# A change to a kernel

A Trainium2 kernel in raw Bass. Each change is traced through the code before it is run; then its result is given, and at the end why.

## The inputs

From the reference program:

~~~python
D_MODEL = 1024
BATCH = 1
SEQ = 512
DEPTH = 1
DEC_BATCH = 8
DEC_SEQ = 4
PAST_LEN = 4096
PAGE_SIZE = 128
MIX_WIDTH = D_MODEL
HGRN_WIDTH = MIX_WIDTH // 2
HGRN_HEADS = 4
HGRN_HEAD_DIM = HGRN_WIDTH // HGRN_HEADS
HGRN_KEY_DIM = 128
HGRN_KEY_WIDTH = HGRN_HEADS * HGRN_KEY_DIM
CONV_DIM = MIX_WIDTH - HGRN_WIDTH
CONV_GROUPS = 8
CONV_K = 3
IN_SIZES = [HGRN_KEY_WIDTH, HGRN_KEY_WIDTH, HGRN_WIDTH, HGRN_WIDTH,
            CONV_DIM, CONV_DIM, CONV_DIM]
N_IN = sum(IN_SIZES)
N_EXPERTS = 16
N_EXPERT_GROUPS = 4
EXPERTS_PER_GROUP = N_EXPERTS // N_EXPERT_GROUPS
TOP_K = 2
EXPERT_FF = 512
CHUNK = 64
ALPHA = (2 * DEPTH) ** 0.25
BETA = (8 * DEPTH) ** -0.25
LN_EPS = 1e-5
RMS_EPS = 1e-6
kernel_name = "hgrn2_shortconv_parallel_moe_decoder_step"
_drawn_inputs = setup_inputs
def setup_inputs(seed: int = 0) -> dict:
    key = jax.random.key(seed)
    ks = jax.random.split(key, 20)
    nrm = jax.random.normal
    f32 = jnp.float32
    return {
        "x_prompt": nrm(ks[0], (BATCH, SEQ, D_MODEL), f32),
        "x_sample": nrm(ks[1], (DEC_BATCH, DEC_SEQ, D_MODEL), f32),
        "state_hgrn": 0.5 * nrm(ks[2], (DEPTH, DEC_BATCH, HGRN_HEADS, HGRN_KEY_DIM, HGRN_HEAD_DIM), f32),
        "state_conv": nrm(ks[3], (DEPTH, DEC_BATCH, CONV_K - 1, CONV_DIM), f32),
        "w_in": nrm(ks[4], (DEPTH, D_MODEL, N_IN), f32) * D_MODEL ** -0.5,
        "w_out": nrm(ks[5], (DEPTH, MIX_WIDTH, D_MODEL), f32) * (MIX_WIDTH ** -0.5 * BETA),
        "lower_bounds": nrm(ks[6], (DEPTH, HGRN_KEY_WIDTH), f32),
        "hgrn_norm_g": 1.0 + 0.02 * nrm(ks[7], (DEPTH, HGRN_WIDTH), f32),
        "conv_w": nrm(ks[8], (DEPTH, CONV_K, CONV_DIM), f32) * CONV_K ** -0.5,
        "conv_norm_g": 1.0 + 0.02 * nrm(ks[9], (DEPTH, CONV_DIM), f32),
        "ln1_g": 1.0 + 0.02 * nrm(ks[10], (DEPTH, D_MODEL), f32),
        "ln1_b": 0.02 * nrm(ks[11], (DEPTH, D_MODEL), f32),
        "ln2_g": 1.0 + 0.02 * nrm(ks[12], (DEPTH, D_MODEL), f32),
        "ln2_b": 0.02 * nrm(ks[13], (DEPTH, D_MODEL), f32),
        "w_router": nrm(ks[14], (D_MODEL, N_EXPERTS), f32) * D_MODEL ** -0.5,
        "router_bias": 0.01 * nrm(ks[15], (N_EXPERTS,), f32),
        "w_gate": nrm(ks[16], (DEPTH, N_EXPERTS, D_MODEL, EXPERT_FF), f32) * D_MODEL ** -0.5,
        "w_up": nrm(ks[17], (DEPTH, N_EXPERTS, D_MODEL, EXPERT_FF), f32) * D_MODEL ** -0.5,
        "w_down": nrm(ks[18], (DEPTH, N_EXPERTS, EXPERT_FF, D_MODEL), f32) * (EXPERT_FF ** -0.5 * BETA),
    }
def setup_inputs(seed=0):
    import zlib
    import numpy as np
    out = dict(_drawn_inputs(seed))
    spreads = {}
    factors = {'ln2_g': 8.329, 'ln2_b': 7.927, 'router_bias': 3.388, 'hgrn_norm_g': 4.1}
    for name, (base, spread) in spreads.items():
        noise = np.random.default_rng([zlib.crc32(name.encode()), seed]).standard_normal(out[name].shape)
        drawn = base * np.exp(spread * noise) if base else spread * noise
        out[name] = __import__('jax').numpy.asarray(drawn.astype(out[name].dtype))
    for name, factor in factors.items():
        out[name] = (out[name] * factor).astype(out[name].dtype)
    return out
~~~

## The kernel

This version passes the check below. Parts that the changes do not touch are left out, as marked.

~~~python
from contextlib import ExitStack
import numpy as np
import concourse.bass as bass
from concourse import mybir
F32 = mybir.dt.float32
F32R = mybir.dt.float32r
U8 = mybir.dt.uint8
I32 = mybir.dt.int32
BF16 = mybir.dt.bfloat16
U32 = mybir.dt.uint32
ALU = mybir.AluOpType
ACT = mybir.ActivationFunctionType
AX = mybir.AxisListType.X
P = 128
D = 1024
KT = D // P
SEQ, DB, DS = 512, 8, 4
NS = DB * DS
T = SEQ + NS
HT = T // 2
NTT = (T + P - 1) // P
H = 4
NC = SEQ // P
# ... lines 24 to 30 left out
E, TOPG, FF = 16, 4, 512
# ... lines 32 to 40 left out
def out_tiles():
    out = []
    for o, (kind, _) in enumerate(ORDER):
        out += [(kind, o, j) for j in range(NTT if kind in TOKEN_MAJOR else CW // P)]
    return out
TILES = out_tiles()
# ... lines 47 to 49 left out
C_ID, C_TRI, C_ONE, C_SEL, C_RST, C_SM = 0, 128, 256, 384, 416, 416 + T
C_QM = C_SM + 90
C_IO = C_QM + DB * NS
C_N = C_IO + P
SM_E16, SM_G4, SM_VAL, SM_SEQ, SM_TOK, SM_BLK = 0, 16, 20, 25, 33, 38
def constants():
# ... lines 56 to 62 left out
    t = np.arange(T)
    c[:, C_RST:C_RST + T] = np.where(t < SEQ, t % P != 0, (t - SEQ) % DS != 0)
# ... lines 65 to 70 left out
    s[:, SM_VAL:SM_VAL + NTT] = (np.arange(NTT)[None, :] * P + p[:, None]) < T
    s[:, SM_SEQ:SM_SEQ + DB] = (p[:, None] // DS) == np.arange(DB)[None, :]
    c[:, C_QM:C_QM + DB * NS] = (np.arange(NS)[None, :] // DS == np.arange(DB)[:, None]).reshape(1, -1)
# ... lines 74 to 79 left out
def build(nc, a):
    ctx = ExitStack()
# ... lines 82 to 87 stand in the diff
        FA = ctx.enter_context(nc.sbuf_tensor("FA", [P, FW], F32))
        RA = ctx.enter_context(nc.sbuf_tensor("RA", [P, 68 * 256], F32R))
# ... lines 90 to 93 left out
        bank = [ctx.enter_context(nc.psum_tensor(f"bank{i}", [P, 512], F32)) for i in range(8)]
        def fa(off, n):
            return FA[:, off:off + n]
# ... lines 97 to 100 left out
        reset = const[:, C_RST:C_RST + T]
# ... lines 102 to 106 left out
        s0_decay = fa(o_small + 88 + H * NC, DB * H)
        rt = fa(o_small + 136, 464)
        assert o_small + 600 <= 2048
        K = 256
# ... lines 111 to 116 stand in the diff
        sg = fa(A0 + NTT * 512, NTT * 512).rearrange("p (t n) -> p t n", t=NTT)
        Q0 = 68 * K
        heads = lambda off: fa(off, H * T).rearrange("p (h t) -> p h t", h=H)
        q, k, b = heads(Q0), heads(Q0 + H * T), heads(Q0 + 2 * H * T)
        Z0 = Q0 + 3 * H * T
        z = heads(Z0)
        yc = heads(Z0)
        E0 = Z0 + H * T
        ex = [heads(E0), heads(E0 + H * T)]
        AT0 = E0 + 2 * H * T
        att = fa(AT0, H * NC * P).rearrange("p (h c t) -> p h c t", h=H, c=NC)
        att_s = fa(AT0 + H * NC * P, H * NS).rearrange("p (h t) -> p h t", h=H)
        U0 = AT0 + H * NC * P + H * NS
        u = fa(U0, 4 * UW).rearrange("p (j t) -> p j t", j=4)
        sq = heads(U0)
        SQ0 = U0 + 4 * UW
        cb = fa(SQ0, 4 * 18).rearrange("p (j t) -> p j t", j=4)
        cb_out = fa(SQ0 + 72, 512)
        assert SQ0 + 72 + 512 <= FW, (SQ0 + 584, FW)
# ... lines 136 to 142 stand in the diff
        o_n = [fa(B0 + 1024, 512), fa(B0 + 1536, 512)]
        q_msk = fa(U0, H * DB * NS).rearrange("p (h b t) -> p h b t", h=H, b=DB)
        r_conv = fa(B0 + 1024, T)[0:8, :]
        xr = fa(E0, NTT * D).rearrange("p (t n) -> p t n", t=NTT)
        ln = fa(Q0, 4 * D).rearrange("p (i n) -> p i n", i=4)
        x1T = [fa(U0, 2 * D).rearrange("p (k t) -> p k t", k=KT),
               fa(B0, 2 * D).rearrange("p (k t) -> p k t", k=KT),
               fa(Z0 + 1024, KT * NS).rearrange("p (k t) -> p k t", k=KT)]
        def half(off, n):
            return fa(off, n // 2).bitcast(BF16)
        row_hot = half(B0, 2 * NTT * P).rearrange("p (s r) -> p s r", s=2 * NTT)
        off_blk = fa(B0 + 1024, 2 * NTT * NBLK).rearrange("p (s b) -> p s b", s=2 * NTT)
        in_blk = half(B0 + 1536, 2 * 2 * NTT * NBLK).rearrange("p (s i b) -> p s i b", s=2 * NTT, i=2)
        H0 = Z0 + 1024 + KT * NS
        tri_h, ones_h, iota_h, choice = half(H0, P), half(H0 + 64, P), half(H0 + 128, P), half(H0 + 192, NTT * E + E)
        row = half(H0 + 256, 2 * NTT)
# ... lines 159 to 164 stand in the diff
            fa(28 * K, NTT * D).rearrange("p (t n) -> p t n", t=NTT)
        split = [[RA[:, (8 * (2 * s + w)) * K:(8 * (2 * s + w) + 8) * K] for w in range(2)] for s in range(3)]
        xT = [RA[:, 32 * K + w * KT * T:32 * K + (w + 1) * KT * T].rearrange("p (k t) -> p k t", k=KT)
              for w in range(2)]
        xgT = [[RA[:, (48 + 8 * par + 4 * w) * K:(52 + 8 * par + 4 * w) * K].rearrange("p (k t) -> p k t", k=KT)
                for w in range(2)] for par in range(2)]
        hT = [RA[:, (64 + 2 * w) * K:(66 + 2 * w) * K].rearrange("p (k t) -> p k t", k=4) for w in range(2)]
# ... lines 172 to 184 left out
        s_cb, s_cbt, s_cbo, s_cbs = sem("conv_tail"), sem("conv_tail_t"), sem("conv_tail_out"), sem("conv_state_stored")
# ... lines 186 to 191 stand in the diff
                                             sem("conv_reciprocal"), sem("conv_scale_spread"))
# ... lines 193 to 197 left out
        s_xr, s_lnp, s_lnp2, s_wr = sem("residual_in"), sem("ln1_params_in"), sem("ln2_params_in"), sem("router_in")
# ... lines 199 to 208 left out
        m_t, m_th, m_tl = sem("moe_x_transposed"), sem("moe_xT_hi"), sem("moe_xT_lo")
        m_hi, m_lo, m_use = sem("moe_hi"), sem("moe_lo"), sem("moe_chunk_used")
# ... lines 211 to 219 left out
        act_tiles = [n for n, (kind, _, _) in enumerate(TILES) if kind not in BY_DVE]
        dve_tiles = [n for n, (kind, _, _) in enumerate(TILES) if kind in BY_DVE]
# ... lines 222 to 231 left out
        def tiles_of(o):
            return [n for n, t in enumerate(TILES) if t[1] == o]
# ... lines 234 to 236 left out
        def conv_pieces(h, pb, ps):
            us = u[:, h, 2 + SEQ:UW].rearrange("p (b t) -> p b t", b=DB)
            return [(u[:, h, 2:2 + HT], pb[:, 0:HT]), (u[:, h, 2 + HT:2 + SEQ], ps[:, 0:SEQ - HT]),
                    (us[:, :, 2:2 + DS], ps[:, SEQ - HT:HT].rearrange("p (b t) -> p b t", b=DB))]
        def x_bank(m):
            return (0, 1, 2, 3, 4, 5, 6, 7, 3, 4)[m]
        def x_place(m):
# ... lines 244 to 249 stand in the diff
            return split[s][w].rearrange("p (k n) -> p k n", k=KT)
        def tok(tt):
            return slice(tt * P, min((tt + 1) * P, T))
        NP_LEVELS = (LEVELS + 1) * H
        OV_ORDER = (0, 1, 4, 5, 2, 3)
        mv1 = rt[:, 8:8 + 2 * NTT].rearrange("p (t s) -> p t s", s=2)
        eps_rms, eps_ln = rt[:, 20:21], rt[:, 21:22]
        shift = rt[:, 128:128 + NTT]
        stats = rt[:, 24:24 + 12 * NTT].rearrange("p (t s) -> p t s", t=NTT)
        NE = NTT * E
        ra = lambda i: rt[:, 88 + i * NE:88 + (i + 1) * NE]
# ... lines 261 to 265 left out
        gw = rt[:, 408:418]
# ... lines 267 to 276 left out
        ss, root = rt[:, 88:88 + 4 * NTT], rt[:, 108:108 + 4 * NTT]
        def raw_place(n, i=0):
            return n % NRAW, 16 * (n // NRAW + 1) + 16 * (6 * RING // NRAW) * i
        def gate_count(bi):
            return 2 if isinstance(bi, int) and bi == 0 else 6 * bi + 0
        def up_count(bi):
            return 4 if isinstance(bi, int) and bi == 0 else 6 * bi + 4
        def down_count(bi):
            if isinstance(bi, int) and bi == E - 1:
# ... lines 286 to 289 left out
        def count_of(bi, j):
            if isinstance(bi, int) and bi == 0:
                return {0: 1, 1: 2, 4: 3, 5: 4}[j]
            if isinstance(bi, int) and bi == E:
# ... lines 294 to 318 left out
        def _(sp):
# ... lines 320 to 345 left out
            for c in range(2, NCH + NWO):
# ... lines 347 to 349 left out
                if c == NCH:
                    sp.wait_ge(s_fill, 16)
                    sp.dma_start(s0, a["state_hgrn"][0].rearrange("b h k v -> k b h v")).then_inc(s_s0, 16)
# ... lines 353 to 356 left out
            sp.dma_start(h_gain, a["hgrn_norm_g"].broadcast_to([P, 512])).then_inc(s_hg, 16)
# ... lines 358 to 364 left out
            for i, name in enumerate(("ln1_g", "ln1_b")):
                sp.dma_start(ln[:, i, :], a[name].broadcast_to([P, D])).then_inc(s_lnp, 16)
# ... lines 367 to 376 stand in the diff
                return w[c * 512:(c + 1) * 512, :].rearrange("(p t) n -> p (t n)", t=4)
            def d_src(e, c):
                w = a["w_down"][0][e] if isinstance(e, int) else a["w_down"][0][bass.ds(e, 1)].squeeze(0)
# ... lines 380 to 385 left out
            def moe_loads(bi, s, chunks=range(6)):
# ... lines 387 to 393 stand in the diff
            sp.wait_ge(s_lo, NCH + NWO - 2)
# ... lines 395 to 400 left out
            for tt in range(NTT):
                sp.wait_ge(s_x1, tt + 1)
# ... lines 403 to 408 stand in the diff
            load(7, source(3, 1, 0))
            moe_loads(2, 2, range(1, 6))
            with sp.Fori(0, (E - 4) // RING) as i:
                for s in range(3, 3 + RING):
# ... lines 413 to 421 stand in the diff
                        with sp.If(v < n_over):
                            e = sp.value_load(itab[0:1, bass.ds(v + 1, 1)], min_val=0, max_val=E - 1)
# ... lines 424 to 429 stand in the diff
                else:
# ... lines 431 to 437 left out
            sp.wait_ge(s_sto, 16)
            sp.wait_ge(s_stp, 16)
        @block.gpsimd
        def _(pool):
            nc.gpsimd.memset(fa(32 * K, D), 0.0).then_inc(s_zero, 1)
            pool.wait_ge(s_zero, 1)
            pool.wait_ge(s_xl, 2 * NTT)
            fill_src = fa(32 * K, D).unsqueeze(1).broadcast_to([P, NOV, D])
            pool.wait_ge(s_lo, 2)
            pool.dma_start(yg_dram[E * P:NBLK * P, :].rearrange("(b p) n -> p b n", p=P), fill_src).then_inc(s_fill, 16)
            def exponents(l):
                L, n = 1 << l, T if l < SLEVELS else SEQ
# ... lines 450 to 453 left out
                mb = mid.broadcast_to(list(bl.shape))
# ... lines 455 to 460 left out
            for (c0, c1, w) in ((0, SEQ, P), (SEQ, T, DS)):
                bv = b[:, :, c0:c1].rearrange("p h (c t) -> p h c t", t=w)
                dv = ex[0][:, :, c0:c1].rearrange("p h (c t) -> p h c t", t=w)
                last = nc.gpsimd.tensor_tensor(dv, bv[:, :, :, w - 1:w].broadcast_to(list(bv.shape)), bv, ALU.subtract)
# ... lines 465 to 467 left out
            seq_cols = const[:, C_QM:C_QM + DB * NS].rearrange("p (b t) -> p b t", b=DB)
            for h in range(H):
                last = nc.gpsimd.tensor_tensor(q_msk[:, h], q[:, h, SEQ:T].unsqueeze(1).broadcast_to([P, DB, NS]), seq_cols, ALU.mult)
            last.then_inc(s_qm, 1)
            pool.wait_ge(s_hg, 16)
            for o in (NCH - 2, NCH - 1):
                half = slice((o % 2) * CW, (o % 2) * CW + CW)
                pool.wait_ge(s_eva, act_tiles.index(tiles_of(o)[-1]) + 1)
                nc.gpsimd.tensor_tensor(sg[:, 0:4, half], sg[:, 0:4, half],
                                        h_gain[:, half].unsqueeze(1).broadcast_to([P, 4, CW]), ALU.mult)
# ... lines 478 to 491 stand in the diff
                    out=xg[par], out_offset=None, in_=x1_dram,
# ... lines 493 to 499 stand in the diff
            y_slot = yg_dram.rearrange("(b p) n -> b p n", p=P)
# ... lines 501 to 504 left out
            def step(bi, par):
                pool.wait_ge(m_t, bi)
# ... lines 507 to 513 left out
            for par in range(2):
                pool.wait_ge(m_st[par], 16 * (E // 2))
# ... lines 516 to 521 stand in the diff
                        gather(E + v, v % 2)
                        store(E + v, v % 2)
                        pool.wait_ge(m_st[v % 2], 16 * (E // 2) + 16 * (v // 2 + 1))
            for tt in range(NTT):
                rows = NS if tt == NTT - 1 else P
                for n, dst in enumerate((y_a, y_b)):
# ... lines 528 to 530 left out
            for tt in range(NTT - 1):
                pool.wait_ge(s_fs, tt + 1)
                nc.gpsimd.tensor_tensor(xr[:, tt, :], xr[:, tt, :], ln[:, 3, :], ALU.add).then_inc(s_yp, 1)
# ... lines 534 to 536 left out
        def _(act):
# ... lines 538 to 542 left out
            def x_hi_front(hf):
                for tt in range(NTT):
# ... lines 545 to 548 left out
                    nc.scalar.activation(xT[0][:, 4 * hf:4 * hf + 4, tok(tt)], src, ACT.Copy).then_inc(s_xh, 1)
            x_hi_front(0)
            act.wait_ge(s_w0, 16)
            nc.scalar.activation(split[0][0][:, 0:1024], raw[0][:, 0:1024], ACT.Copy).then_inc(s_h0, 1)
            x_hi_front(1)
            def hi(o):
# ... lines 555 to 560 left out
                nc.scalar.activation(split[o % 2][0][:, cs], raw[o % 3][:, cs], ACT.Copy).then_inc(s_hi, 1)
            def evacuate(o):
                for n in tiles_of(o):
                    kind, _, j = TILES[n]
                    if kind in BY_DVE:
# ... lines 566 to 590 left out
            for o in range(NCH + 1):
                if o >= 2:
                    evacuate(o - 2)
                if o == 2:
                    act.wait_ge(s_pt, 1)
                    nc.scalar.activation(params[:, 0:84], bank[7][:, 0:84], ACT.Copy).then_inc(s_pp, 1)
# ... lines 597 to 606 left out
                if o == 9:
                    act.wait_ge(s_selt, 1)
                    act.wait_ge(s_b, H)
                    nc.scalar.activation(const[0:8, C_RST:C_RST + 4 * P], bank[7][0:8, :], ACT.Copy).then_inc(s_sel, 1)
                if o == NCH - 1:
# ... lines 612 to 618 left out
                    nc.scalar.activation(cb_out[0:18, :], bank[7][0:18, :], ACT.Copy).then_inc(s_cbo, 1)
# ... lines 620 to 625 left out
            for j in range(4):
                act.wait_ge(s_cf, 2 * j + 2)
                nc.scalar.activation(xT[0][:, 4 + j, :], yc[:, j, :], ACT.Copy).then_inc(s_ch, 1)
# ... lines 629 to 636 left out
            def o_hi(i):
# ... lines 638 to 640 left out
                nc.scalar.activation(xT[0][:, 0:4, tok(tt)], o_bank(tt)[:, 0:4 * rows].rearrange("p (h t) -> p h t", h=H),
                                     ACT.Copy).then_inc(s_oh_, 1)
# ... lines 643 to 655 left out
            def normalise(tt):
                act.wait_ge(s_var, tt + 1)
                nc.scalar.activation(rt[:, tt:tt + 1], mv1[:, tt, 1:2], ACT.Sqrt, bias=eps_ln).then_inc(s_std, 1)
            def copy_x1T(tt):
                n = P if tt < 4 else NS
                for hf in range(2):
                    m = 2 * tt + hf
                    act.wait_ge(s_1t, m + 1)
                    nc.scalar.activation(x1T[tt // 2][:, 4 * hf:4 * hf + 4, (tt % 2) * P:(tt % 2) * P + n],
                                         x1t_bank(m)[:, 0:4 * n].rearrange("p (k t) -> p k t", k=4), ACT.Copy).then_inc(s_1c, 1)
# ... lines 666 to 672 left out
            nc.scalar.activation(rt[:, 440:441], eps_ln, ACT.Exp)
            for tt in range(3, NTT):
# ... lines 675 to 683 stand in the diff
                f = slot_free_count(bi, j)
                if f is not None:
                    act.wait_ge(m_use, f)
                nc.scalar.activation(split[split_slot(bi, j)][0], raw[place], ACT.Copy).then_inc(m_hi, 1)
            def x_hi(bi, par):
                for c in range(2):
                    act.wait_ge(m_t, bi + 1)
                    nc.scalar.activation(xgT[par][0][:, 4 * c:4 * c + 4, :], bank[c][:, :].rearrange("p (k t) -> p k t", k=4),
                                         ACT.Copy).then_inc(m_th, 1)
            def h_hi(bi):
                act.wait_ge(m_ht, bi + 1)
                nc.scalar.activation(hT[0][:, :, :], bank[4][:, :].rearrange("p (k t) -> p k t", k=4),
# ... lines 696 to 702 stand in the diff
                act.wait_ge(m_use, down_count(bi))
                if not (isinstance(bi, int) and bi < 2):
                    act.wait_ge(m_st[par], store_count(bi, par))
                nc.scalar.activation(ysb[par][:, 0:512], bank[5][:, :], ACT.Copy).then_inc(m_ya, 1)
            def step(bi, par, s=None, i=0):
                first, last = isinstance(bi, int) and bi == 0, isinstance(bi, int) and bi == E - 1
# ... lines 709 to 741 left out
            with act.If(0 < n_over):
                with act.Fori(0, NOV // RING) as i:
                    for r in range(RING):
                        v, par = RING * i + r, r % 2
                        with act.If(v < n_over):
                            x_hi(E + v, par)
                            for s in range(6):
# ... lines 749 to 753 left out
                                nc.scalar.activation(split[s % 3][0], raw[place], ACT.Copy).then_inc(m_hi, 1)
# ... lines 755 to 760 left out
                            nc.scalar.activation(ysb[par][:, 0:512], bank[5][:, :], ACT.Copy).then_inc(m_ya, 1)
            nc.scalar.activation(shift[:, 0:1], eps_ln, ACT.Sqrt)
            for tt in range(NTT):
# ... lines 764 to 767 left out
                if tt < NTT - 1:
                    act.wait_ge(s_fr, tt + 1)
                    nc.scalar.activation(xr[:, tt, :], xr[:, tt, :], ACT.Copy, scale=rt[:, tt:tt + 1]).then_inc(s_fs, 1)
        @block.vector
        def _(dve):
            tt_, ts_, stt = nc.vector.tensor_tensor, nc.vector.tensor_scalar, nc.vector.scalar_tensor_tensor
# ... lines 774 to 798 left out
            def evacuate(o):
                for n in tiles_of(o):
                    kind, _, j = TILES[n]
# ... lines 802 to 827 left out
                    else:
                        tt_(yc[:, h, 0:HT], yc[:, h, 0:HT], pb[:, 0:HT], ALU.mult)
                        tt_(yc[:, h, HT:T], yc[:, h, HT:T], ps[:, 0:HT], ALU.mult).then_inc(s_evd, 1)
# ... lines 831 to 838 left out
            def take_pairs(li):
                for h in range(H):
# ... lines 841 to 843 left out
                    if li == 0:
                        tt_(att[:, h, :, :], src, ident.unsqueeze(1).broadcast_to([P, NC, P]), ALU.mult).then_inc(s_pc, 1)
# ... lines 846 to 848 left out
                if li <= SLEVELS:
                    src = bank[7][0:NS, 0:H * NS].rearrange("p (h t) -> p h t", h=H)
                    if li == 0:
                        tt_(att_s[0:NS], src, ident[0:NS, 0:NS].unsqueeze(1).broadcast_to([NS, H, NS]), ALU.mult).then_inc(s_ps, 1)
# ... lines 853 to 857 left out
            for o_ in range(NCH + 1):
# ... lines 859 to 868 left out
                if o_ == 3:
                    dve.wait_ge(s_eva, 4)
                    stt(ex[0][:, :, :], z[:, :, :], -1.0, z[:, :, :], ALU.mult, ALU.max).then_inc(s_abs, 1)
                if o_ == 4:
                    dve.wait_ge(s_lnf, 1)
                    link(stt(z[:, :, :], z[:, :, :], 0.0, ex[0][:, :, :], ALU.min, ALU.subtract))
                    for h in range(H):
                        nc.vector.tensor_tensor_scan(b[:, h, :], reset, z[:, h, :], 0.0, ALU.mult, ALU.add).then_inc(s_b, 1)
# ... lines 877 to 881 left out
                if o_ == NCH - 1:
# ... lines 883 to 892 left out
                    nc.vector.tensor_copy(k_tok_s[0:NS], bank[4][0:NS, :].rearrange("p (h k) -> p h k", h=H)).then_inc(s_ktc, 1)
# ... lines 894 to 900 left out
            for c in range(NC):
# ... lines 902 to 905 left out
                else:
                    dve.wait_ge(s_st, c)
                    for h in range(H):
                        last = stt(state[:, c, h, :], state[:, c - 1, h, :], p_decay[:, h, c:c + 1], pb[:, h * P:(h + 1) * P],
                                   ALU.mult, ALU.add)
# ... lines 911 to 920 left out
            for i, tt in enumerate(range(NTT)):
# ... lines 922 to 925 left out
                nc.vector.tensor_reduce(ss[0:rows, 4 * i:4 * i + 4], o_sq[i % 2][0:rows, :].rearrange("p (h v) -> p h v", h=H),
                                        AX, ALU.add).then_inc(s_red, 1)
# ... lines 928 to 936 left out
                tt_(p3, p3, rr.unsqueeze(2).broadcast_to([rows, H, P]), ALU.mult).then_inc(s_on, 1)
# ... lines 938 to 940 left out
            def ln_gain(tt):
                dve.wait_ge(s_var, tt + 1)
                stt(xr[:, tt, :], xr[:, tt, :], mv1[:, tt, 0:1], ln[:, 0, :], ALU.subtract, ALU.mult).then_inc(s_xgn, 1)
            def ln_out(tt):
                dve.wait_ge(s_std, tt + 1)
                link(nc.vector.reciprocal(rt[:, tt:tt + 1], rt[:, tt:tt + 1]))
                dve.wait_ge(s_xgn, tt + 1)
                stt(xr[:, tt, :], xr[:, tt, :], rt[:, tt:tt + 1], ln[:, 1, :], ALU.mult, ALU.add).then_inc(s_x1, 1)
            def add_mix(half, tt):
# ... lines 950 to 954 left out
                stt(dst, dst, ALPHA, w_bank(half, tt)[0:rows, :], ALU.mult, ALU.add).then_inc(s_wc, 1)
# ... lines 956 to 969 stand in the diff
            nc.vector.tensor_copy(iota_h, const[:, C_IO:C_IO + P])
            nc.vector.memset(choice[:, 4 * E:NE + E], 0.0)
            for tt in range(NTT):
# ... lines 973 to 980 stand in the diff
                add_mix(1, tt)
# ... lines 982 to 985 left out
            bias_b = rt[:, 448:464].unsqueeze(1).broadcast_to([P, NTT, E])
# ... lines 987 to 992 left out
            prod = fa(B0 + 1024, 2 * NE)
            slot_f, tf, blk = rb(584, 2 * NTT), rb(600, 16), rb(616, 2 * NTT)
            bc = lambda v, n: v.unsqueeze(2).broadcast_to([P, v.shape[1], n])
# ... lines 996 to 1001 left out
            tt_(t3(r_l)[:, 0:4], bank[6][:, 0:4 * E].rearrange("p (t e) -> p t e", e=E), bias_b[:, 0:4], ALU.add)
            link(tt_(r_l[0:NS, 4 * E:NE], bank[6][0:NS, 4 * E:NE], rt[0:NS, 448:464], ALU.add))
# ... lines 1004 to 1007 left out
            tt_(pv[:, :, 0:2], p4[:, :, 0:2], p4[:, :, 2:4], ALU.add)
            tt_(pv[:, :, 2:4], p4[:, :, 0:4:2], p4[:, :, 1:4:2], ALU.add)
            tt_(pv[:, :, 4:5], p4[:, :, 0:1], p4[:, :, 3:4], ALU.add)
            link(tt_(pv[:, :, 5:6], p4[:, :, 1:2], p4[:, :, 2:3], ALU.add))
# ... lines 1012 to 1014 left out
            def first_max(out, vals, mxv, order, n):
                link(tt_(out, vals, bc(mxv, n), ALU.is_equal))
                link(tt_(out, out, order.unsqueeze(1).broadcast_to([P, NTT, n]), ALU.mult))
# ... lines 1018 to 1020 left out
            gmask = g1.unsqueeze(2).broadcast_to([P, NTT * TOPG, TOPG])
# ... lines 1022 to 1029 left out
            tt_(choice[0:NS, 4 * E:NE], r_o1[0:NS, 4 * E:NE], r_o2[0:NS, 4 * E:NE], ALU.add).then_inc(s_oh, 1)
# ... lines 1031 to 1057 left out
            for n in range(2):
# ... lines 1059 to 1061 left out
                tt_(row_hot[:, sl], iota_h.unsqueeze(1).broadcast_to([P, NTT, P]),
                    row[:, sl].unsqueeze(2).broadcast_to([P, NTT, P]), ALU.is_equal).then_inc(s_hot, 1)
# ... lines 1064 to 1074 left out
            def first_lo(n):
                dve.wait_ge(m_hi, n + 1)
                sl = split[split_slot(0, (0, 1, 4)[n])]
                tt_(sl[1], raw[n], f(sl[0]), ALU.subtract).then_inc(m_lo, 1)
            def mlo(bi, j, s=None, i=0):
# ... lines 1080 to 1082 left out
                tt_(sl[1], raw[place], f(sl[0]), ALU.subtract).then_inc(m_lo, 1)
# ... lines 1084 to 1092 left out
            def y_half(bi, par):
# ... lines 1094 to 1096 left out
                nc.vector.tensor_copy(ysb[par][:, 512:D], bank[6][:, :]).then_inc(m_yd, 1)
# ... lines 1098 to 1144 left out
            with dve.If(0 < n_over):
                with dve.Fori(0, NOV // RING) as i:
                    for r in range(RING):
                        v, par = RING * i + r, r % 2
                        with dve.If(v < n_over):
                            x_lo(E + v, par)
                            for s in range(6):
# ... lines 1152 to 1154 left out
                                tt_(split[s % 3][1], raw[raw_place(6 * E + 6 * r + s)[0]], f(split[s % 3][0]), ALU.subtract).then_inc(m_lo, 1)
# ... lines 1156 to 1158 left out
                                    dve.wait_ge(m_sg, E + v + 1)
                                    tt_(hbuf, silu_g, bank[3][:, :], ALU.mult).then_inc(m_h, 1)
# ... lines 1161 to 1172 stand in the diff
                sums = [bank[i][0:rows, :] for i in sum_banks(tt)]
                out = xr[0:rows, tt, :]
# ... lines 1175 to 1181 left out
                for g in range(2):
                    last = stt(out[:, 512 * g:512 * g + 512], sums[g], mv1[0:rows, tt, 0:1],
                               ln[0:rows, 2, 512 * g:512 * g + 512], ALU.subtract, ALU.mult)
# ... lines 1185 to 1187 left out
                nc.vector.reciprocal(rt[0:rows, tt:tt + 1], rt[0:rows, tt:tt + 1]).then_inc(s_fr, 1)
            dve.wait_ge(s_fr, NTT)
            stt(out, out, rt[0:rows, tt:tt + 1], ln[0:rows, 3, :], ALU.mult, ALU.add).then_inc(s_y1, 1)
        @block.tensor
        def _(pe):
            mm, tr = nc.tensor.matmul, nc.tensor.transpose
# ... lines 1194 to 1229 left out
            def project(o):
                pe.wait_ge(s_lo, o + 1)
                wh, wl = chunk_weights(o % 2, 0), chunk_weights(o % 2, 1)
                for n in tiles_of(o):
                    kind, _, j = TILES[n]
# ... lines 1235 to 1330 left out
            def prompt_o(c):
# ... lines 1332 to 1334 left out
                for h in range(H):
                    vh = slice(h * P, (h + 1) * P)
                    last = mm(bank[c][:, vh], att[:, h, c, :], v_tok[:, c, vh], start=True, stop=(c == 0))
                    if c:
                        last = mm(bank[c][:, vh], q[:, h, cols], state[:, c - 1, h, :], start=False, stop=True)
# ... lines 1340 to 1358 left out
            for h in range(H):
                vh = slice(h * P, (h + 1) * P)
                mm(bank[6][0:NS, vh], att_s[0:NS, h, :], v_tok[0:NS, 4, vh], start=True, stop=False)
                for bi in range(DB):
                    last = mm(bank[6][0:NS, vh], q_msk[:, h, bi, :], s0[:, bi, h, :], start=False, stop=(bi == DB - 1))
# ... lines 1364 to 1367 left out
            def mix(half, conv, tt):
# ... lines 1369 to 1372 left out
                for kt in range(4):
                    for i, (x_, w_) in enumerate(((0, wh), (0, wl), (1, wh))):
                        last = mm(w_bank(half, tt)[0:rows, :], xT[x_][:, k0 + kt, tok(tt)], w_[:, kt, :],
                                  start=(conv and kt == 0 and i == 0), stop=(not conv and kt == 3 and i == 2))
                last.then_inc(s_w, 1)
# ... lines 1378 to 1386 stand in the diff
            mix(0, True, 0)
# ... lines 1388 to 1394 left out
            mix(0, True, 4)
# ... lines 1396 to 1403 stand in the diff
                for kt in range(KT):
                    last = mm(bank[6][0:rows, tt * E:(tt + 1) * E], x1T[tt // 2][:, kt, c0:c0 + rows], wr[:, kt, :],
# ... lines 1406 to 1419 left out
            def last_mix(n):
                conv, tt = LAST_UNITS[n]
                if tt:
                    pe.wait_ge(s_wc, tt)
# ... lines 1424 to 1430 stand in the diff
            last_mix(6)
# ... lines 1432 to 1435 left out
            last_mix(9)
            for tt in range(2, NTT):
# ... lines 1438 to 1454 stand in the diff
                    rows, i = P if tt < 4 else NS, n * NTT + tt
                    for w in range(2):
                        last = mm(bank[5][:, 0:NBLK], row_hot[0:rows, i, :], in_blk[0:rows, i, w, :],
                                  start=(i == 0 and w == 0), stop=(i == 2 * NTT - 1 and w == 1))
            last.then_inc(s_tab, 1)
            def x_turn(bi, par):
                pe.wait_ge(m_xg[par], 8 * (bi - par) + 16)
                if not (isinstance(bi, int) and bi == 0):
# ... lines 1463 to 1466 left out
                last.then_inc(m_t, 1)
            def gate_up(out, par, slot, c, wait):
                pe.wait_ge(m_lo, wait)
                w = [split[slot][i].rearrange("p (t n) -> p t n", t=4) for i in range(2)]
                for t in range(4):
                    kt = 4 * c + t
                    for i, (x_, w_) in enumerate(((0, 0), (0, 1), (1, 0))):
                        last = mm(out[:, :], xgT[par][x_][:, kt, :], w[w_][:, t, :],
                                  start=(kt == 0 and i == 0), stop=(kt == KT - 1 and i == 2))
                last.then_inc(m_use, 1)
            def down(slot, c, wait):
                pe.wait_ge(m_lo, wait)
                w = [split[slot][i].rearrange("p (t n) -> p t n", t=2) for i in range(2)]
                for t in range(2):
                    kt = 2 * c + t
                    for i, (x_, w_) in enumerate(((0, 0), (0, 1), (1, 0))):
                        for g in range(2):
                            last = mm(bank[5 + g][:, :], hT[x_][:, kt, :], w[w_][:, t, 512 * g:512 * g + 512],
                                      start=(kt == 0 and i == 0), stop=(kt == 3 and i == 2))
                last.then_inc(m_use, 1)
            def h_turn(bi):
                pe.wait_ge(m_h, bi + 1)
                if not (isinstance(bi, int) and bi == 0):
# ... lines 1490 to 1494 left out
            def down_ready(bi):
                pe.wait_ge(m_hl, bi + 1)
                if not (isinstance(bi, int) and bi == 0):
                    pe.wait_ge(m_ya, bi)
                    pe.wait_ge(m_yd, bi)
            def step(bi, par):
                first, last = isinstance(bi, int) and bi == 0, isinstance(bi, int) and bi == E - 1
# ... lines 1502 to 1512 left out
                if not last:
# ... lines 1514 to 1520 stand in the diff
            step(2, 0)
# ... lines 1522 to 1550 left out
            def weigh(tt, d, src, first, last):
                rows = P if tt < 4 else NS
                for g, i in enumerate(sum_banks(tt)):
                    ins = mm(bank[i][0:rows, :], diag[0:rows, d, 0:rows], src[0:rows, tt, 512 * g:512 * g + 512],
# ... lines 1555 to 1589 left out
~~~

## The check

Each version is built for the chip and then run in the instruction-level simulator with its race detector on. The run must end, and the outputs must be finite and agree with the reference within bounds. A version can fail by a data race, a semaphore race, a deadlock, NaN or inf, wrong values, a read of memory that it has not written, or a refusal by the build. The simulator fills memory that was never written with NaN and refuses most reads of bytes that still belong to an earlier tile. The race detector takes semaphore waits and drains, with what follows from them, as order. Queue order serves between TensorE's matmuls and transposes, except in the row-tile case below; on another engine it does not order a compute instruction's write after an earlier compute instruction's read, whatever the distance. It also counts as data races, when nothing orders them, two engines on one PSUM bank and 32-partition quadrant, reads included; two matmuls from different row tiles of one tiling mode into one bank and quadrant; and two Pool instructions in which different Q7 cores both read or both write the same 16 partitions, the cores being counted from each operand's start partition. A wait on an engine's compute instruction covers its earlier compute instructions. Most reads of SBUF or PSUM bytes last written under another tensor's name are refused, padding included.

## Change 1, to the kernel above

~~~diff
--- before.py
+++ after.py
@@ -82,6 +82,7 @@
     def sem(name):
         return ctx.enter_context(nc.semaphore(name))
     with ctx:
+        su_dram = nc.dram_tensor("sample_updates", (H, P, DB * P), F32, kind="Internal").ap()
         x1_dram = nc.dram_tensor("x1_by_token", (T, D), F32, kind="Internal").ap()
         yg_dram = nc.dram_tensor("y_by_slot", (NBLK * P, D), F32, kind="Internal").ap()
         FW = 35472
@@ -111,6 +112,7 @@
         raw = [fa(8 * K + 2048 * i, 2048) for i in range(6)]
         raw += [fa(68 * K, 2048), fa(68 * K + 2 * H * T, 2048)]
         s0 = fa(32 * K, 4096).rearrange("p (b h v) -> p b h v", b=DB, h=H)
+        s0_end = fa(48 * K, 4096).rearrange("p (b h v) -> p b h v", b=DB, h=H)
         A0 = 48 * K
         xn = fa(A0, NTT * D).rearrange("p (t n) -> p t n", t=NTT)
         v_tok = fa(A0, NTT * 512).rearrange("p (t n) -> p t n", t=NTT)
@@ -136,7 +138,8 @@
         k_tok = fa(E0 + H * T, H * NC * P).rearrange("p (h c k) -> p h c k", h=H, c=NC)
         state = fa(E0, NC * H * P).rearrange("p (c h v) -> p c h v", c=NC, h=H)
         k_tok_s = fa(Q0 + H * T, 512).rearrange("p (h k) -> p h k", h=H)
-        v_msk = fa(Q0 + H * T + 512, DB * P).rearrange("p (b v) -> p b v", b=DB)
+        v_msk = [fa(off, DB * P).rearrange("p (b v) -> p b v", b=DB)
+                 for off in (Q0 + H * T + 512, AT0 + NTT * D - 2 * H * T)]
         h_gain = fa(Q0 + H * T + 1536, 512)
         B0 = Q0 + 2 * H * T
         o_sq = [fa(B0, 512), fa(B0 + 512, 512)]
@@ -159,6 +162,8 @@
         xg = [fa(56 * K, D), fa(60 * K, D)]
         wr = fa(Z0, KT * E).rearrange("p (k e) -> p k e", k=KT)
         silu_g, hbuf = fa(64 * K, 512), fa(66 * K, 512)
+        su_out = [fa(off, DB * P) for off in (U0, U0 + DB * P, 64 * K, 60 * K)]
+        su_end = [fa(off, DB * P).rearrange("p (b v) -> p b v", b=DB) for off in (Q0, Q0 + DB * P, B0, B0 + DB * P)]
         ysb = [fa(U0, D), fa(U0 + D, D)]
         diag = fa(Z0, (1 + 2 * NTT) * P).rearrange("p (i r) -> p i r", i=1 + 2 * NTT)
         y_a, y_b = fa(8 * K, NTT * D).rearrange("p (t n) -> p t n", t=NTT), \
@@ -186,6 +191,8 @@
         s_kt, s_ktc = sem("k_transposed"), sem("k_token_major")
         s_su, s_st, s_o, s_oc = sem("state_update"), sem("state_ready"), sem("o_made"), sem("o_copied")
         s_vm, s_sus, s_s0n, s_sto = sem("v_masked"), sem("sample_update"), sem("sample_state"), sem("sample_states_stored")
+        s_sue, s_sud, s_end, s_ovd = (sem("sample_update_copied"), sem("sample_update_stored"), sem("states_and_updates_in"),
+                                      sem("overflow_done"))
         s_stp = sem("prompt_state_stored")
         s_selt, s_sel = sem("groups_transposed"), sem("groups_t_ready")
         s_csq, s_cms, s_crt, s_crc, s_cbc = (sem("conv_squares"), sem("conv_mean_square"), sem("conv_root"),
@@ -244,6 +251,8 @@
             n = P if m % NTT < 4 else NS
             c0 = P if m == 2 * NTT - 1 else 0
             return bank[x_bank(m)][:, c0:c0 + 4 * n]
+        def update_bank(n):
+            return bank[(0, 1, 2, 3, 7, 0, 1, 2)[n]]
         def sum_banks(tt):
             return ((0, 1), (2, 3), (4, 7), (5, 6), (0, 1))[tt]
         def chunk_weights(s, w):
@@ -367,10 +376,6 @@
             sp.wait_ge(s_cl, 4)
             sp.dma_start(wr, a["w_router"].rearrange("(k p) e -> p k e", p=P)).then_inc(s_wr, 16)
             sp.dma_start(rt[:, 448:464], a["router_bias"].unsqueeze(0).broadcast_to([P, E])).then_inc(s_wr, 16)
-            sp.wait_ge(s_s0n, 2 * H)
-            sp.dma_start(a["out_hgrn_sample"][0].rearrange("b h k v -> k b h v"), s0).then_inc(s_sto, 16)
-            for i, name in ((2, "ln2_g"), (3, "ln2_b")):
-                sp.dma_start(ln[:, i, :], a[name].broadcast_to([P, D])).then_inc(s_lnp2, 16)
             w_gu = [a["w_gate"][0], a["w_up"][0]]
             def gu_src(which, e, c):
                 w = w_gu[which][e] if isinstance(e, int) else w_gu[which][bass.ds(e, 1)].squeeze(0)
@@ -387,7 +392,6 @@
                 for j in chunks:
                     sp.wait_ge(m_lo, count_of(bi, j) - NRAW)
                     load(count_of(s, j) - 1, source(j, bi, bi - 1))
-            sp.wait_ge(s_sto, 16)
             load(3, source(5, 0, None))
             load(4, source(0, 1, 0))
             load(5, source(1, 1, 0))
@@ -403,6 +407,11 @@
                 rows = P if tt < 4 else NS
                 sp.dma_start(x1_dram[tt * P:tt * P + rows, :], xr[0:rows, tt, :]).then_inc(s_x1s, 16)
             load(6, source(2, 1, 0))
+            for h in range(H):
+                sp.wait_ge(s_sue, 2 * h + 2)
+                sp.dma_start(su_dram[h], su_out[h]).then_inc(s_sud, 16)
+            for i, name in ((2, "ln2_g"), (3, "ln2_b")):
+                sp.dma_start(ln[:, i, :], a[name].broadcast_to([P, D])).then_inc(s_lnp2, 16)
             moe_loads(1, 1, (4, 5))
             moe_loads(2, 2, (0,))
             sp.wait_ge(m_t, 1)
@@ -413,9 +422,24 @@
                     moe_loads(RING * i + s, s)
             moe_loads(E - 1, E - 1)
             moe_loads(E, E, (2, 3))
+            def states_again():
+                sp.dma_start(s0_end, a["state_hgrn"][0].rearrange("b h k v -> k b h v")).then_inc(s_end, 16)
+            def updates_again(h):
+                sp.dma_start(su_end[h].rearrange("p b v -> p (b v)"), su_dram[h]).then_inc(s_end, 16)
+            sp.wait_ge(s_sud, 16 * H)
+            sp.wait_ge(m_lo, 6 * E - 2)
+            sp.wait_ge(m_t, E)
+            states_again()
+            sp.wait_ge(m_lo, 6 * E - 1)
+            updates_again(0)
+            updates_again(1)
+            sp.wait_ge(m_lo, 6 * E)
+            updates_again(2)
+            updates_again(3)
             sp.wait_ge(s_slot, 3)
             n_over = sp.value_load(itab[0:1, 0:1], min_val=0, max_val=NOV)
             with sp.If(0 < n_over):
+                sp.wait_ge(s_end, 16 * (H + 1))
                 with sp.Fori(0, NOV // RING) as i:
                     for r in range(RING):
                         v = RING * i + r
@@ -424,6 +448,12 @@
                             for o, j in enumerate(OV_ORDER):
                                 sp.wait_ge(m_lo, 6 * E + 6 * v + o + 1 - NRAW)
                                 load(6 * E + 6 * r + o, source(j, e, e))
+                sp.wait_ge(s_ovd, 1)
+                states_again()
+                for h in range(H):
+                    updates_again(h)
+            sp.wait_ge(s_s0n, H)
+            sp.dma_start(a["out_hgrn_sample"][0].rearrange("b h k v -> k b h v"), s0_end).then_inc(s_sto, 16)
             for tt in range(NTT):
                 if tt < NTT - 1:
                     sp.wait_ge(s_yp, tt + 1)
@@ -478,14 +508,15 @@
                 nc.gpsimd.tensor_tensor(sg[0:NS, 4, half], sg[0:NS, 4, half], h_gain[0:NS, half], ALU.mult).then_inc(s_sg, 1)
             seq_mask = small[0:NS, SM_SEQ:SM_SEQ + DB].unsqueeze(2).broadcast_to([NS, DB, P])
             def mask_values(h):
-                nc.gpsimd.tensor_tensor(v_msk[0:NS], v_tok[0:NS, 4, h * P:(h + 1) * P].unsqueeze(1).broadcast_to([NS, DB, P]),
+                nc.gpsimd.tensor_tensor(v_msk[h % 2][0:NS], v_tok[0:NS, 4, h * P:(h + 1) * P].unsqueeze(1).broadcast_to([NS, DB, P]),
                                         seq_mask, ALU.mult).then_inc(s_vm, 1)
             mask_values(0)
             pool.wait_ge(s_stp, 16)
             pool.wait_ge(s_o, NTT)
             nc.gpsimd.memset(xr[:, 4, :], 0.0).then_inc(s_xr0, 1)
-            for h in range(1, H):
-                pool.wait_ge(s_sus, 2 * h)
+            mask_values(1)
+            for h in range(2, H):
+                pool.wait_ge(s_sus, 2 * (h - 1))
                 mask_values(h)
             def gather(bi, par):
                 pool.indirect_dma_start(
@@ -493,7 +524,9 @@
                     in_offset=bass.IndirectOffsetOnAxis(ap=ids[:, bi:bi + 1].bitcast(U32), axis=0)).then_inc(m_xg[par], 16)
             pool.wait_ge(s_x1s, 16 * NTT)
             pool.wait_ge(s_ids, 1)
+            pool.wait_ge(s_vm, H)
             gather(0, 0)
+            pool.wait_ge(s_sud, 16 * H)
             gather(1, 1)
             pool.wait_ge(m_t, 1)
             gather(2, 0)
@@ -516,6 +549,7 @@
             pool.wait_ge(s_slot, 3)
             n_over = pool.value_load(itab[0:1, 0:1], min_val=0, max_val=NOV)
             with pool.If(0 < n_over):
+                pool.wait_ge(s_end, 16 * (H + 1))
                 for v in range(NOV):
                     with pool.If(v < n_over):
                         pool.wait_ge(m_t, E + v)
@@ -675,9 +709,20 @@
                 copy_x1T(tt)
             act.wait_ge(s_rl, 1)
             nc.scalar.activation(r_p, r_l, ACT.Exp).then_inc(s_re, 1)
-            for n, j in enumerate((0, 1, 4)):
+            def copy_update(n):
+                act.wait_ge(s_sus, n + 1)
+                nc.scalar.activation(su_out[n // 2][:, 512 * (n % 2):512 * (n % 2) + 512], update_bank(n)[:, :],
+                                     ACT.Copy).then_inc(s_sue, 1)
+            def first_hi(n, j):
                 act.wait_ge(m_raw[n], 16)
                 nc.scalar.activation(split[split_slot(0, j)][0], raw[n], ACT.Copy).then_inc(m_hi, 1)
+            for n in range(4):
+                copy_update(n)
+            first_hi(0, 0)
+            first_hi(1, 1)
+            for n in range(4, 2 * H):
+                copy_update(n)
+            first_hi(2, 4)
             def mhi(bi, j, s=None, i=0):
                 place, loaded = raw_place(count_of(bi if s is None else s, j) - 1, i)
                 act.wait_ge(m_raw[place], loaded)
@@ -696,7 +741,9 @@
                                      ACT.Copy).then_inc(m_hh, 1)
             def silu(bi):
                 act.wait_ge(m_use, gate_count(bi))
-                if not (isinstance(bi, int) and bi == 0):
+                if isinstance(bi, int) and bi == 0:
+                    act.wait_ge(s_sud, 16 * H)
+                else:
                     act.wait_ge(m_h, bi)
                 nc.scalar.activation(silu_g, bank[2][:, :], ACT.Silu).then_inc(m_sg, 1)
             def y_half(bi, par):
@@ -956,14 +1003,6 @@
                 dve.wait_ge(s_wc, n)
                 nc.vector.bn_stats(stats[:, tt, 6 * half:6 * half + 6], xr[:, tt, cols]).then_inc(s_dv, 1)
                 chain[0] += 1
-            def new_states(h):
-                for g in range(2):
-                    dve.wait_ge(s_sus, 2 * h + g + 1)
-                    for i in range(4):
-                        bi = 4 * g + i
-                        last = stt(s0[:, bi, h, :], s0[:, bi, h, :], s0_decay[:, bi * H + h:bi * H + h + 1],
-                                   bank[1 + g][:, i * P:(i + 1) * P], ALU.mult, ALU.add)
-                    last.then_inc(s_s0n, 1)
             dve.wait_ge(s_o, NTT)
             nc.vector.tensor_copy(tri_h, tri)
             nc.vector.tensor_copy(ones_h, ones)
@@ -973,8 +1012,6 @@
                 add_mix(0, tt)
                 if tt == 1:
                     lo(NCH + 2)
-                if tt < H:
-                    new_states(tt)
             lo(NCH + 3)
             dve.wait_ge(s_lnp, 32)
             for tt in range(NTT):
@@ -1161,12 +1198,20 @@
                             dve.wait_ge(m_use, 6 * E + 6 * v + 6)
                             dve.wait_ge(m_st[par], 16 * (E // 2 + r // 2) + 8 * RING * i)
                             nc.vector.tensor_copy(ysb[par][:, 512:D], bank[6][:, :]).then_inc(m_yd, 1)
+                nc.vector.memset(rt[:, 441:442], 0.0).then_inc(s_ovd, 1)
+                dve.wait_ge(s_end, 32 * (H + 1))
             ts_(diag[:, 0, :], ident, ALPHA, None, ALU.mult).then_inc(s_diag, 1)
             for tt in range(NTT):
                 rows = P if tt < 4 else NS
                 for n in range(2):
                     ts_(diag[0:rows, 1 + 2 * tt + n, 0:rows], ident[0:rows, 0:rows],
                         gw[0:rows, n * NTT + tt:n * NTT + tt + 1], None, ALU.mult).then_inc(s_diag, 1)
+            dve.wait_ge(s_end, 16 * (H + 1))
+            for h in range(H):
+                for bi in range(DB):
+                    last = stt(s0_end[:, bi, h, :], s0_end[:, bi, h, :], s0_decay[:, bi * H + h:bi * H + h + 1],
+                               su_end[h][:, bi, :], ALU.mult, ALU.add)
+                last.then_inc(s_s0n, 1)
             dve.wait_ge(s_lnp2, 32)
             for tt in range(NTT):
                 rows = P if tt < 4 else NS
@@ -1378,9 +1423,10 @@
             def sample_updates(h):
                 pe.wait_ge(s_vm, h + 1)
                 for g in range(2):
-                    if h:
-                        pe.wait_ge(s_s0n, 2 * h + g - 1)
-                    mm(bank[1 + g][:, :], k_tok_s[0:NS, h, :], v_msk[0:NS, 4 * g:4 * g + 4, :],
+                    n = 2 * h + g
+                    if n >= 5:
+                        pe.wait_ge(s_sue, n - 4)
+                    mm(update_bank(n)[:, :], k_tok_s[0:NS, h, :], v_msk[h % 2][0:NS, 4 * g:4 * g + 4, :],
                        start=True, stop=True).then_inc(s_sus, 1)
             pe.wait_ge(s_cl, 4)
             pe.wait_ge(s_st, NC)
@@ -1396,8 +1442,6 @@
             for tt in range(NTT):
                 pe.wait_ge(s_ol, tt + 1)
                 mix(0, False, tt)
-                if tt < H:
-                    sample_updates(tt)
             def logits(tt):
                 rows, c0 = P if tt < 4 else NS, (tt % 2) * P
                 pe.wait_ge(s_1c, 2 * tt + 2)
@@ -1424,7 +1468,6 @@
                 mix(1, conv, tt)
             for n in range(6):
                 last_mix(n)
-            pe.wait_ge(s_s0n, 2 * H)
             pe.wait_ge(s_wc, NTT)
             pe.wait_ge(s_wr, 32)
             turn_x1(0)
@@ -1438,17 +1481,19 @@
                 turn_x1(tt)
                 logits(tt - 1)
             logits(NTT - 1).then_inc(s_lg, 1)
-            def keep_clock(n):
+            def keep_clock(n, to):
                 idle = RA[:, 32 * K + KT * T:32 * K + KT * T + 640]
                 for _ in range(n):
-                    mm(bank[0][:, :], idle[:, 512:640], idle[:, 0:512], start=True, stop=True)
-            keep_clock(16)
+                    mm(to[:, :], idle[:, 512:640], idle[:, 0:512], start=True, stop=True)
+            sample_updates(0)
+            sample_updates(1)
+            keep_clock(4, bank[5])
             pe.wait_ge(s_oh, 1)
             mm(bank[4][:, 0:NE + E], tri_h, choice, start=True, stop=False)
             for j in range(1, NTT + 1):
                 last = mm(bank[4][:, j * E:NE + E], ones_h, choice[:, 0:NE + E - j * E], start=False, stop=(j == NTT))
             last.then_inc(s_rk, 1)
-            keep_clock(12)
+            sample_updates(2)
             for n in range(2):
                 pe.wait_ge(s_hot, n + 1)
                 for tt in range(NTT):
@@ -1514,7 +1559,10 @@
                     x_turn(bi + 1, 1 - par)
                 gate_up(bank[3], par, split_slot(bi, 4), 0, count_of(bi, 4))
                 gate_up(bank[3], par, split_slot(bi, 5), 1, count_of(bi, 5))
-            keep_clock(28)
+            sample_updates(3)
+            pe.wait_ge(s_sue, 4)
+            keep_clock(16, bank[3])
+            pe.wait_ge(s_sue, 2 * H)
             x_turn(0, 0)
             step(0, 0)
             step(1, 1)
~~~

### Trace

1. Hunks in order.
- New `su_dram` (H, P, 1024) in DRAM.
- `s0_end` at FA 12288..16384 (K=256).
- `v_msk` becomes two buffers.
- New `su_out[0..3]` and `su_end[0..3]`.
- New semaphores `s_sue`, `s_sud`, `s_end`, `s_ovd`.
- `update_bank(n)` = banks 0,1,2,3,7,0,1,2.
- SP: the `s_s0n` wait, the state store and the ln2 loads are removed from the early place; `wait_ge(s_sto, 16)` goes; update stores and ln2 loads follow `load(6)`; reloads at the end; the final state store reads `s0_end`.
- Pool: `mask_values(1)` earlier; new waits on `s_vm`, `s_sud`, `s_end`.
- ACT: `copy_update`, `first_hi`; `silu(0)` waits `s_sud`.
- DVE: `new_states` removed; the state update moves to the end.
- PE: `sample_updates` moved after the logits; `keep_clock` takes a bank.

2. Addresses. T=544, H*T=2176. Q0=17408, k=19584, B0=21760, Z0=23936, E0=26112, AT0=30464, U0=30464+2048+128=32640.
- `v_msk[0]` = 20096..21120, `k_tok_s` = 19584..20096.
- `v_msk[1]` = 30464+5120−4352 = 31232..32256; `xr` = 26112..31232 ends just below.
- `ln` = 17408..21504, so `ln[2]`, `ln[3]` = 19456..21504 cover `k_tok_s` and `v_msk[0]`.
- `su_out`: 32640, 33664, 16384, 15360 (the last is `xg[1]`, the third is `silu_g` and `hbuf`).
- `su_end`: 17408..19456 (`raw[6]`, `ln[0:2]`) and 21760..23808 (`raw[7]`).
- `s0_end` covers `v_tok` (12288..14848), `raw[5]` (12288..14336) and both `xg`.
All are views of FA, so no foreign tensor name arises.

3. `v_msk[1]` lies inside `att`. Does `mask_values(1)` overwrite what TensorE still reads? `pool.wait_ge(s_o, NTT)` precedes it, and the `att` matmuls produce `s_o`. For h=2, `s_sus>=2` covers both reads of `v_msk[0]`; for h=3, `s_sus>=4` covers `v_msk[1]`. Closed.

4. The ln2 loads overwrite `k_tok_s` and `v_msk[0]`. They follow `s_sue>=8`, whose copy waited `s_sus>=8`, the last update matmul. Ordered.

5. Deadlock around the updates? PE: updates 0,1 need `s_vm` 1,2, which need no `s_sus`. `sample_updates(2)`: n=4 has no `s_sue` wait, n=5 waits `s_sue>=1`. ACT copies 0..3 follow the Exp behind `s_rl`, which needs only the logits. n=6,7 wait `s_sue` 2,3. ACT then runs `first_hi(0,0)`, `first_hi(1,1)` on earlier loads and copies 4..7. Pool: `s_sud>=64` needs `s_sue>=8` and SP past `load(6)`, which sits before it as in the old order. `x_turn(0,0)` needs only `gather(0,0)`. No cycle.

6. PSUM banks. n=5,6,7 reuse banks 0,1,2 after copies 0,1,2 by the waits above. `keep_clock(16, bank[3])` follows `s_sue>=4`, the copy of bank 3. `x_turn(0,0)` writes banks 0,1 after `s_sue>=8`. First uses of banks 0..3 come after `logits(4)`, which waited `s_1c>=10`, so every `x1t_bank` read by ACT is done; `s_x1` behind each `turn_x1` covers DVE's `add_mix` reads of `w_bank`. `keep_clock(4, bank[5])`: same chain, and `bank[5]` is next written by PE itself. Bank 7 at n=4 comes after `s_oh`. Whether DVE later reads bank 7 in routing is in lines left out.

7. `su_out[0,1]` overlay `x1T[0]` (U0, 2048). `copy_update(0)` waits `s_sus>=1`, a matmul after all logits, and a wait on an engine's compute instruction covers its earlier compute instructions. `q_msk` at U0 is read earlier on PE still. Later `ysb` at U0: ACT `y_half(0)` follows `silu(0)` with `s_sud>=64`; DVE's half follows `m_sg` from that silu. Closed.

8. `su_out[2]` (16384..17408) and `su_out[3]` (15360..16384) lie in `sg` (14848..17408). Pool writes `sg` before `mask_values(0)`, covered through `s_vm`, `s_sus`. DVE's readers precede the `s_x1` chain. `hbuf` is written after `m_sg`; `gather(1,1)` follows `s_sud>=64`. `gather(0,0)` writes 14336..15360, which takes in the tail of `v_tok`, after `s_vm>=4`. That pair is ordered.

9. The removed `sp.wait_ge(s_sto, 16)` guarded `load(3..5)`. It implied the store of `s0` (8192..12288 = `raw[3]`, `raw[4]`), hence `s_s0n>=8`, `s_sus>=8` and `s_vm>=4`, so all four `mask_values`.
- `raw[3]`, `raw[4]`: the remaining readers of `s0` are the sample matmuls behind `s_o`. `sp.wait_ge(s_lo, NCH + NWO - 2)` is met by DVE `lo` calls near `dve.wait_ge(s_o, NTT)`; the exact count rests on unseen constants.
- `raw[5]` = 2048+5·2048 = 12288..14336, which is `v_tok` tiles 0..3. `mask_values` reads `v_tok[:, 4, :]` = 12288+2048 = 14336..14848. That is outside `raw[5]`, so the Pool reads are untouched. The reads of tiles 0..3 are `prompt_o` and state matmuls; the printed `sp.wait_ge(s_cl, 4)` belongs to the conv path, and its place against `s_o` is left out.
- `moe_loads` is defined before line 394, so `s_lo` wait at 394 follows the loads by line number: the diff puts `load(3)` at about line 391, ahead of it. So `load(3..5)` sit behind only `s_cl>=4` and the waits of lines 358 to 364.
- The ln1 loads at 365 overwrite `q` (17408..19456), read by `prompt_o` until the last `s_o`, and run before these loads on SP in the passing code. They are legal only when SP has already waited past every `q` reader on PE. The sample matmuls into bank 6 follow `prompt_o` in PE text but read `q_msk`, not `q`. The `xr` loads (`s_xr`) overwrite `state` at E0 and `k_tok`; the wait itself is in lines 358 to 364, left out. `s_o>=NTT` there would cover `s0`; that line cannot be confirmed.

10. End reloads. `states_again` follows `m_lo>=94` and `m_t>=16` (last reads of `xg`). Chunk number n=count−1 sits in `raw[n%8]`, taking NRAW=8 from the eight `raw` entries: count 94 is n=93, place 5; count 95 is place 6; count 96 is place 7. These match `s0_end`, `su_end[0,1]`, `su_end[2,3]`. `mlo` follows `m_hi`, which covers ACT's read. `su_dram` is read after `s_sud>=64`.

11. `s_end`. Five DMAs give 80; every wait is for the full 80 or 160. With overflow, SP waits 80 before overwriting `raw`, Pool waits 80 before gathers, and SP reloads after `s_ovd`, set by DVE after its last overflow copy behind `m_use`. DVE waits 160 in the branch. The second increments follow SP's own wait for 80; Pool's wait at 80 precedes its gathers, which precede `s_ovd`. No ambiguity.

12. `y_a` = 2048..7168 and `y_b` = 7168..12288 stop below `s0_end`. `ln[2:4]` avoid `su_end`. `s0_decay` sits in the small area below `rt`. The `stt` has SBUF inputs from partition 0; `s_s0n` counts 4, SP waits 4, and the final `s_sto>=16` still holds. `rt[:, 441]` is next to, not on, 440.

13. Weighing. No printed line shows a fault; each new overlay has a matching wait. The riskiest access is `load(3)`/`load(4)` onto `s0` without `s_sto`, closed only if SP has already passed `s_o` in the omitted lines; next is `gather(0,0)` on `v_tok`, closed by `pool.wait_ge(s_vm, H)`. The forecast is a pass, with a data race as the main alternative.

Verdict before the run: it passes the check (chance of passing: 62 in 100).

### Result

The version passed the check.

## Why change 1 passed

A near version failed with a data race:

~~~text
RaceCondition: Single-core race (core 0)
WRITE(FA) without proper synchronization with prior op READ(FA) which is Pool instruction #36, but this WRITE is only synchronized with Pool instructions through #35. The current op is SDMA packets on SWDGE queue 0 (qPoolDynamic) engines 0,1,2,3,4,5,6,7,8,9,10,11,12,13,14,15 (#1 on engine 0).
Prior Instruction I-675 :  PL TensorTensor wait:S[sample_update]>=4 out=[dt.float32@FA_set+31232:[[35472, 32], [1, 1024]]] in=[dt.float32@FA_set+14720:[[35472, 32], [0, 8], [1, 128]], dt.float32@FA_set+985:[[35472, 32], [1, 8], [0, 128]]] op=AluOpType.mult  update:S[v_masked]++1
[cut]
~~~

From that version to this one:

~~~diff
--- before.py
+++ after.py
@@ -525,4 +525,5 @@
             pool.wait_ge(s_x1s, 16 * NTT)
             pool.wait_ge(s_ids, 1)
+            pool.wait_ge(s_vm, H)
             gather(0, 0)
             pool.wait_ge(s_sud, 16 * H)
~~~

The weakest place is `gather(0, 0)`. It writes `xg[0]`, FA 14336..15360, and `mask_values` reads `v_tok[0:NS, 4, ...]`, 14336..14848.

The message names the reader: input at 14720 = 14336 + 3·128, output at 31232 = `v_msk[1]`, wait `sample_update>=4`. That is `mask_values(3)`. The message is cut before the writer's own line, but it names a DMA into FA on the Pool queue. By elimination that is `gather(0, 0)`: later Pool DMAs onto these bytes come after `pool.wait_ge(s_sud, 16 * H)`, which implies `s_vm>=4`.

The rule comes from the check, and the message applies it: outside TensorE, queue order does not put a write after an earlier compute instruction's read; a semaphore wait or a drain does. `pool.wait_ge(s_vm, H)` waits for the fourth `s_vm` increment, which `mask_values(3)` makes, and it is the one line the near version lacks.

Before the change the gather needed no such line. `s_x1s` followed `s_x1`, which DVE raised after `new_states(3)`; that waited `s_sus>=8`, behind `s_vm>=4`. The change removes `new_states` and moves `sample_updates(3)` behind `s_tab`. What remains likely runs through `s_ids` (its producer is left out) and `sample_updates(2)`, so it reaches only `s_vm>=3`. This fits the message's "through #35" against reader #36.

Neither version's behaviour on a chip is shown: not run.

The trace in hindsight. The forecast was right. Step 8 decided it by placing `gather(0,0)` on tile 4 of `v_tok` behind `s_vm>=4`; step 13 ranked this second, though the near version fails there.

Step 9's "sit behind only `s_cl>=4` and the waits of lines 358 to 364" is false: the printed `sp.wait_ge(s_fill, 16)` also precedes those loads. The addresses and counts recompute correctly.

Steps 3, 6, 8 and 9 rested partly on left-out lines, and step 10 inferred `NRAW` as 8 from the eight `raw` entries, its definition being left out. The pass settles, for the simulator run, the doubts over `load(3)`..`load(5)` without `s_sto` and over bank 7; the ordering lines stay unseen. Whether the overflow branch of step 11 executed is not shown.

To carry over. When a change moves the consumer of a semaphore later in raw Bass, list the writes that were ordered only through that consumer's chain. Here a DMA that overwrites bytes read by an earlier compute instruction on its own Pool queue needed a wait that covers that instruction, or an explicit drain.
